# A change to a kernel

A Trainium2 kernel in raw Bass. Each change is traced through the code before it is run; then its result is given, and at the end why.

## The inputs

From the reference program:

~~~python
D_MODEL = 1024
BATCH = 1
SEQ = 512
DEPTH = 2
DEC_BATCH = 8
DEC_SEQ = 1
PAST_LEN = 4096
PAGE_SIZE = 128
N_BRANCH = 4
BR_WIDTH = D_MODEL // N_BRANCH
HEAD_DIM = 64
N_HEADS = BR_WIDTH // HEAD_DIM
RW_H = N_HEADS
RET_H = N_HEADS
GDN_H = N_HEADS
HG_H = N_HEADS
RW_LORA_W = D_MODEL // 16
RW_LORA_A = D_MODEL // 16
RW_LORA_G = D_MODEL // 8
RW_COLS = 3 * BR_WIDTH + RW_LORA_W + RW_LORA_A + RW_LORA_G
RW_GN_EPS = 64e-5
RET_COLS = 4 * BR_WIDTH
ROPE_BASE = 10000.0
GDN_CONV = 4
GDN_CONV_CH = 3 * BR_WIDTH
GDN_COLS = 4 * BR_WIDTH + 2 * GDN_H
HG_COLS = 4 * BR_WIDTH
GATE_COLS = N_BRANCH * D_MODEL
OFF_RET = RW_COLS
OFF_GDN = OFF_RET + RET_COLS
OFF_HG = OFF_GDN + GDN_COLS
OFF_GATE = OFF_HG + HG_COLS
IN_COLS = OFF_GATE + GATE_COLS
D_FF = ((8 * D_MODEL + 3 * 256 - 1) // (3 * 256)) * 256
CHUNK = 64
NORM_EPS = 1e-6
kernel_name = 'hybrid_rwkv7_retnet_gdn_hgrn2_step'
~~~

The reference program's inputs, by name, type and shape:

~~~text
x_prompt: float32 [1, 512, 1024]
x_sample: float32 [8, 1, 1024]
c_prompt: float32 [1, 1024]
c_sample: float32 [8, 1024]
state_rwkv: float32 [2, 8, 4, 64, 64]
state_rwkv_shift: float32 [2, 8, 1, 1024]
state_ret: float32 [2, 8, 4, 64, 64]
state_gdn: float32 [2, 8, 4, 64, 64]
state_gdn_conv: float32 [2, 8, 3, 768]
state_hgrn: float32 [2, 8, 4, 64, 64]
ada_w: float32 [2, 1024, 6144]
ada_b: float32 [2, 6144]
norm_mix_w: float32 [2, 1024]
w_in: float32 [2, 1024, 8200]
rw_mu: float32 [2, 1024]
rw_w0: float32 [2, 256]
rw_w2: float32 [2, 64, 256]
rw_a0: float32 [2, 256]
rw_a2: float32 [2, 64, 256]
rw_g2: float32 [2, 128, 256]
rw_k_k: float32 [2, 256]
rw_k_a: float32 [2, 256]
rw_r_k: float32 [2, 4, 64]
rw_ln_w: float32 [2, 256]
rw_ln_b: float32 [2, 256]
gdn_conv_w: float32 [2, 4, 768]
gdn_a_log: float32 [2, 4]
gdn_dt_bias: float32 [2, 4]
gdn_norm_w: float32 [2, 64]
hg_lb_logits: float32 [2, 256]
hg_norm_w: float32 [2, 256]
w_branch: float32 [2, 4, 256, 1024]
w_out: float32 [2, 1024, 1024]
norm_ffn_w: float32 [2, 1024]
w_gate_up: float32 [2, 1024, 5632]
w_down: float32 [2, 2816, 1024]
final_norm_w: float32 [1024]
~~~

## The kernel

This version passes the check below. Parts that the changes do not touch are left out, as marked.

~~~python
from contextlib import ExitStack
import numpy as np
import concourse.bass as bass
from concourse import mybir
F32 = mybir.dt.float32
F32R = mybir.dt.float32r
U8 = mybir.dt.uint8
ALU = mybir.AluOpType
ACT = mybir.ActivationFunctionType
AX_X = mybir.AxisListType.X
P128 = 128
D = 1024
KT = D // P128
SEQ, DEC = 512, 8
TT = SEQ + DEC
HALF = TT // 2
DEPTH = 2
HD = 64
CH = 128
BLK = 32
# ... lines 21 to 30 left out
HG, RW, GD, RT = range(4)
# ... lines 32 to 44 left out
CONSTS, NCONST = columns(
    ("ident", 128), ("ones", 128), ("blocks", 128), ("rot", 128), ("row0", 128), ("row64", 128), ("incl", 128),
# ... lines 47 to 50 left out
N_ADA = 6 * KT
N_ADA_FIRST = 2 * KT
ADA_STEP = 4
ADA_TILES = ADA_STEP // 2
N_COND = ADA_STEP * P128
# ... lines 56 to 61 stand in the diff
          GD: [10, 10, 8, 8, 4] + [5] * DIAGONAL,
          RT: [8, 4, 8]}
PAIR = {HG: [4] * 6, RW: [3, 3, 3, 3, 4, 4],
# ... lines 65 to 69 left out
def plan_layer():
    def gates(n):
        return [("gate", n, m) for m in range(KT)]
    def project(n):
        return [("proj", n, m) for m in range(8)] + ([("beta", n, 0)] if n == GD else [])
    def with_modulation(n, tasks):
        m = N_ADA_FIRST + ADA_STEP * sum(PARTS_BESIDE[x] for x in range(n))
        first = len(tasks) - 2 * PARTS_BESIDE[n]
        out = tasks[:first]
        for i in range(first, len(tasks), 2):
            out += [("ada", n, m), tasks[i], ("ada", n, m + ADA_TILES), tasks[i + 1], ("turn", n, m)]
# ... lines 81 to 86 left out
    for n in (HG, RW, GD, RT):
        tasks, stages, given, idle = beside[n], STAGES[n], 0, 0
        for i in range(stages):
# ... lines 90 to 94 left out
            if n == RW and i in EARLY_AFTER:
                assert ("beta", GD, 0) in tasks[:given]
                plan.append(("mix", EARLY, EARLY_AFTER[i]))
    return plan + gates(RT)
def first_modulation():
    out = []
    for m in range(0, N_ADA_FIRST, ADA_TILES):
        out.append(("ada", m))
        if m and m % ADA_STEP == 0:
            out.append(("turn", m - ADA_STEP))
    return out + [("turn", N_ADA_FIRST - ADA_STEP)]
def wall_tiles():
    tiles = [("ada", m) for m in range(N_ADA_FIRST)]
    for kind, n, m in plan_layer():
        if kind == "ada":
            tiles += [("ada", m + j) for j in range(ADA_TILES)]
        if kind in ("proj", "gate"):
# ... lines 112 to 117 left out
def beside_inner(layer):
    if layer == DEPTH - 1:
        return {f: [] for f in range(-1, FT + 1)}
    out = {f: [] for f in range(-1, FT + 1)}
    out[-1] = [("ada", 0), ("ada", 2)]
    out[0] = [("turn", 0)]
    for f, m in ((3, 4), (9, 8)):
        out[f], out[f + 2], out[f + 3] = [("ada", m)], [("ada", m + ADA_TILES)], [("turn", m)]
    out[FT] = [("ada", 12), ("ada", 14), ("turn", 12)]
    return out
def wall_uses(layer):
    tiles = wall_tiles()
    coming = {f: [("ada", m + j) for kind, m in x if kind == "ada" for j in range(ADA_TILES)]
              for f, x in beside_inner(layer).items()}
# ... lines 132 to 135 left out
def loads(uses):
    order = list(range(len(uses)))
    for i in range(ADA_TILES, len(uses)):
        if uses[i][0] != "ada" and uses[i - 1][0] == "ada":
            at = order.index(i)
            order[at - ADA_TILES:at + 1] = [i] + order[at - ADA_TILES:at]
    slot, turn, previous = {}, {}, {}
    held, times = [None] * RING, [0] * RING
    for i in order:
        r = min(range(RING), key=lambda r: -1 if held[r] is None else held[r])
        assert held[r] is None or held[r] < i and all(x is not None for x in held)
# ... lines 147 to 149 left out
        turn[i] = times[r]
    return order, slot, turn, previous
class Count:
    def __init__(self):
        self.n = {}
    def next(self, sem):
        self.n[sem.num] = self.n.get(sem.num, 0) + 1
        return self.n[sem.num]
def build(nc, xt, wall, wbranch, wsmall, params, lora, cond, consts, masks, rope, rettab, logits, fnorm, shift,
# ... lines 159 to 161 left out
    with ctx:
        def sb(name, shape, dt=F32):
            return ctx.enter_context(nc.sbuf_tensor(name, shape, dt))
# ... lines 165 to 218 left out
        S = sb("S", [P128, 2, P128])
# ... lines 220 to 237 left out
        mx = ctx.enter_context(nc.psum_tensor("mx", [P128, 4, 512], F32))
        gm = ctx.enter_context(nc.psum_tensor("gm", [P128, 2, 2, 512], F32))
# ... lines 240 to 245 left out
        H_parts, MG_parts, AF_parts = ({"hi": a, "lo": b} for a, b in ((H_hi, H_lo), (MG_hi, MG_lo), (AF_hi, AF_lo)))
# ... lines 247 to 250 left out
        def cst(name):
            a, n = CONSTS[name]
            return CN[:, a:a + n]
# ... lines 254 to 291 left out
        i64b = cst("i64").unsqueeze(1).to_broadcast([P128, 16, HD])
# ... lines 293 to 295 left out
        for name in ["weights_used", "wb_loaded0", "wb_loaded1", "gemm_done", "evac0", "evac1", "gate_used", "gate_ready",
                     "mix_done_v", "mix_done_a", "operands_v", "operands_a", "for_scalar", "for_vector",
# ... lines 298 to 304 left out
        gemm_done, evac = s["gemm_done"], [s["evac0"], s["evac1"]]
        gate_used, gate_ready = s["gate_used"], s["gate_ready"]
        mix_done_v, mix_done_a = s["mix_done_v"], s["mix_done_a"]
        operands_v, operands_a = s["operands_v"], s["operands_a"]
# ... lines 309 to 325 left out
        LG = WK[:, 0, 0, 0:2 * DEPTH].rearrange("p (l t) -> p l t", l=DEPTH)
        LE = WK[:, 0, 0, 16:16 + 2 * DEPTH].rearrange("p (l t) -> p l t", l=DEPTH)
# ... lines 328 to 331 left out
        first = first_modulation()
        first_use, product, shared = [], 0, 0
        for kind, _ in first:
            product += 1
            if kind == "ada":
                shared += 1
                first_use += [(weights_used, shared), (gemm_done, product)]
        sums_after = first.index(("ada", N_ADA_FIRST - 2 * ADA_TILES))
        with nc.Block() as blk:
            @blk.sync
            def _(sp):
                for dst, src in ((CI, cond), (CN[:, :], consts)):
                    sp.dma_start(dst, src).then_inc(cond_loaded, 16)
                for i in range(N_ADA_FIRST):
# ... lines 346 to 352 left out
                        sp.wait_ge(*first_use[i - RING])
                    sp.dma_start(ring[:, i % RING], wall[0, TILE["ada", i]]).then_inc(ring_full[i % RING], 16)
            @blk.tensor
            def _(pe):
                used, products = 0, 0
                pe.wait_ge(cond_ready, 2)
                for x, (kind, m) in enumerate(first):
                    g = products
                    products += 1
                    if g >= 2:
                        pe.wait_ge(evac[g % 2], g // 2)
                    out = gm[:, g % 2]
                    if kind == "ada":
                        for i in range(ADA_TILES):
                            pe.wait_ge(ring_full[used % RING], 16 * (used // RING + 1))
                            w = ring[:, used % RING].rearrange("p (j a) m -> p j (a m)", j=2)
                            used += 1
# ... lines 370 to 375 left out
                    else:
                        last = first.index(("ada", m + ADA_TILES))
# ... lines 378 to 384 left out
                    if x == sums_after:
                        pe.wait_ge(squares_ready, 1)
                        for hf in range(2):
                            ins = pe.matmul(mx[:, hf, 0:HALF], cst("ones"), H[:, 0, HALF * hf:HALF * (hf + 1)],
# ... lines 389 to 391 left out
            def _(dve):
# ... lines 393 to 400 left out
                dve.tensor_reduce(PICK[:, :], cst("ident").rearrange("p (c n) -> p n c", c=4), AX_X, ALU.add
# ... lines 402 to 405 left out
                for l in range(1, DEPTH):
                    step(dve.tensor_tensor(top, top, LG[:, l, :], ALU.max))
                for l in range(DEPTH):
# ... lines 409 to 411 left out
                for l in range(1, DEPTH):
# ... lines 413 to 415 left out
                step(dve.tensor_reduce(WK[:, 3, 0, 0:8].rearrange("p (h q) -> p q h", h=2),
                                       cst("ident").rearrange("p (q h x) -> p q h x", h=2, x=SBLK), AX_X, ALU.add))
                step(dve.tensor_reduce(HALVES[:, :], WK[:, 3, 0, 0:8].rearrange("p (h q) -> p h q", h=2), AX_X, ALU.add))
                for l in range(1, DEPTH):
# ... lines 420 to 427 left out
                for kind, m in first:
                    product += 1
                    if kind == "turn":
                        dve.wait_ge(gemm_done, product)
                        dve.transpose(MT9[:, :], gm[:, (product - 1) % 2, 0, 0:P128]).then_inc(evac[(product - 1) % 2], 1)
# ... lines 433 to 437 left out
                    if (kind, m) == ("turn", 0):
# ... lines 439 to 448 left out
            def _(act):
# ... lines 450 to 452 left out
                for x, (kind, m) in enumerate(first):
# ... lines 454 to 458 left out
                    if (kind, m) == ("ada", 0):
                        act.wait_ge(init_step, 2 * DEPTH + 2)
# ... lines 461 to 472 left out
        for layer in range(DEPTH):
# ... lines 474 to 535 left out
            on_scalar = {j for j, (i, _) in enumerate(splits)
# ... lines 537 to 539 left out
            for x, (kind, n, m) in enumerate(plan):
                products += 2 if kind == "gate" else kind != "mix"
                if kind == "gate" and n in (RW, GD):
# ... lines 543 to 549 left out
            def _(sp):
# ... lines 551 to 553 left out
                def load_tile(i):
                    while i in LOADS[loaded[0]:]:
                        x = LOADS[loaded[0]]
                        loaded[0] += 1
                        if PREVIOUS[x] is not None:
                            sp.wait_ge(*last_use[PREVIOUS[x]])
                        tile = TILE[uses[x]]
                        sp.dma_start(ring[:, SLOT[x]], wall[layer + 1, tile] if tile < N_ADA_FIRST else wall_l[tile]
                                     ).then_inc(ring_full[SLOT[x]], 16)
                i, b = 0, 0
                for kind, n, m in plan:
                    if kind == "proj" and (n, m) == (HG, 2):
                        sp.dma_start(wsm[:, :, :], of_layer(wsmall).rearrange("l p k n -> (l p) k n")
                                     ).then_inc(small_loaded, 16)
                    if kind == "proj" and (n, m) == (HG, 4):
                        sp.dma_start(xsave, X[:, :, :]).then_inc(x_saved, 16)
                    if kind == "ada":
                        for _ in range(ADA_TILES):
                            load_tile(i)
                            i += 1
                    if kind in ("proj", "gate"):
                        load_tile(i)
                        i += 1
                    if kind == "gate" and m % 2:
# ... lines 578 to 581 left out
                while i < len(uses):
                    if uses[i] == ("gu", 2 * RING) and layer + 1 < DEPTH:
                        sp.wait_ge(gemm_done, first_inner)
                        for dst, src in ((PR[:, :], params[layer + 1]), (LO[:, :, :], lora[layer + 1]),
                                         (SHI[:, :, :], shift[layer + 1]), (CVI[:, :, :, :], convst[layer + 1])):
# ... lines 587 to 590 left out
            def _(pool):
                zero = cst("zero").unsqueeze(2).to_broadcast([P128, 8, P128])
# ... lines 593 to 619 left out
                            pool.tensor_tensor(MG[:, m, :], MG[:, m, :], GT[:, :], ALU.add).then_inc(gate_used, 1)
                    split(j)
            @blk.tensor
# ... lines 623 to 630 stand in the diff
                    used[0] += 1
                    pe.wait_ge(ring_full[SLOT[i]], 16 * TURN[i])
                    return ring[:, SLOT[i]]
                def bank():
                    g = used[1]
                    used[1] += 1
                    if g >= 2:
                        pe.wait_ge(evac[g % 2], g // 2)
                    return gm[:, g % 2]
                def split_tile():
                    i = used[0]
                    used[0] += 1
                    pe.wait_ge(parts_ready, count.next(parts_ready))
                    return {"hi": w_hi[:, (count.n[parts_ready.num] - 1) // 2 % 2], "lo": ring_lo[:, SLOT[i]]}
                def second_half():
                    pe.wait_ge(parts_ready, count.next(parts_ready))
                def split_product(out, w, src, k, first, last):
                    for a, b in PARTS:
                        for hf in range(2):
                            ins = pe.matmul(out[:, hf, 0:HALF], w[a][:, k, :], src[b][:, k, HALF * hf:HALF * (hf + 1)],
                                            start=first and a == "lo", stop=last and a == b)
                            if last and (a, b, hf) == ("hi", "hi", 1):
                                ins.then_inc(gemm_done, 1)
                            yield ins
                def large(src, w=None, rows=P128, due=None):
                    halved = w is None
                    w = w or split_tile()
                    out = bank()
                    for k in range(KT):
                        if due:
                            due(k)
                        if halved and k == 4:
                            second_half()
                        yield from split_product(out[0:rows], w, src, k, k == 0, k == KT - 1)
                def beta():
                    pe.wait_ge(beta_split, 2)
                    yield from large(H_parts, {"hi": wsm_hi, "lo": wsm_lo}, 64)
                def gate(n, m):
                    yield from large(H_parts)
                    if m == 0:
                        pe.wait_ge(branch_ready, count.next(branch_ready))
                    if m % 2 == 0:
                        pe.wait_ge(wb_loaded[m // 2 % 2], 16 * (2 * n + m // 4 + 1))
                    out = bank()
                    for hf in range(2):
                        for k in range(2):
                            ins = pe.matmul(out[:, hf, 0:HALF], WB[:, m // 2 % 2, m % 2, k, :],
                                            Y[:, k, HALF * hf:HALF * (hf + 1)], start=k == 0, stop=k == 1)
                            if (hf, k) == (1, 1):
                                ins.then_inc(gemm_done, 1)
                            yield
                def ada(m):
                    k0 = KT // 2 * (m // ADA_TILES % 2)
                    out = bank()
                    for k in range(0, KT // 2, 2):
                        w = ring_tile().rearrange("p (j a) m -> p j (a m)", j=2)
                        for j in range(2):
                            c = (k + j) % 4 * QUARTER
                            ins = pe.matmul(out[c:c + QUARTER, 0, :], CS[:, NMOD * (k0 + k + j):NMOD * (k0 + k + j) + QUARTER], w[:, j, :], start=True,
                                            stop=True)
                            if j:
                                ins.then_inc(gemm_done if k + j == KT // 2 - 1 else weights_used, 1)
                            yield
                            yield
                def turn(rooms, m):
                    out = bank()
                    for h in range(2):
                        room = rooms[(m // ADA_TILES + h) % len(rooms)].rearrange("p (j a r) -> p a j r", j=ADA_STEP, a=4)
                        for a in range(4):
                            ins = pe.matmul(out[QUARTER * a:QUARTER * (a + 1), 0, 0:P128], PICK[:, :], room[:, a],
                                            start=h == 0, stop=h == 1)
                        if h:
                            ins.then_inc(gemm_done, 1)
                        yield
                tasks = [x for x in plan if x[0] != "mix"]
                current = [None]
                begun, finished, due = [0], [0], [0]
                may_begin, mixed = [False], set()
# ... lines 709 to 714 stand in the diff
                                  "gate": lambda: gate(n, m), "ada": lambda: ada(m), "turn": lambda: turn(AD[n], m)}[kind]()
                def may_start():
                    i = begun[0]
                    return (i < len(tasks) and may_begin[0] and (tasks[i][0] != "gate" or tasks[i][1] in mixed)
                            and sum(products_of[:i + 1]) <= sum(products_of[:due[0]]) + 2)
                def fill(most=FILL):
                    for _ in range(most):
                        if current[0] is None and may_start():
                            begin()
                        if current[0] is None:
                            break
                        if next(current[0], "end") == "end":
                            current[0] = None
                            finished[0] += 1
                def finish():
                    due[0] += 1
                    if finished[0] >= due[0]:
                        return
                    if current[0] is None:
                        begin()
                    for _ in current[0]:
                        pass
                    current[0] = None
                    finished[0] += 1
                def h_tile(k):
                    pe.wait_ge(operands_v, count.next(operands_v))
                def feature_sums():
                    for hf in range(2):
                        ins = pe.matmul(mx[:, hf, 0:HALF], cst("ones"), H[:, 0, HALF * hf:HALF * (hf + 1)],
                                        start=True, stop=True)
                    ins.then_inc(mix_done_a, 1)
                def over_pair(weights, src):
                    for t in range(2):
                        for hf in range(2):
                            ins = pe.matmul(mx[:, 2 * t + hf, 0:HALF], weights(t), src(t)[:, HALF * hf:HALF * (hf + 1)],
                                            start=True, stop=True)
                    return ins
                def head_sums(src):
                    return over_pair(lambda t: cst("blocks"), lambda t: src[:, t, :])
                def to_tokens(j, src):
                    for t in range(2):
                        for c in range(NC):
                            ins = pe.transpose(mx[:, 2 * j + t, CH * c:CH * (c + 1)], src[:, t, CH * c:CH * (c + 1)],
                                               cst("ident"))
                    return ins
                def scores(j, cp, kk, qq):
                    for t in range(2):
                        for ci in range(2):
                            for e in range(2):
                                c = slice(CH * (2 * cp + ci), CH * (2 * cp + ci + 1))
# ... lines 765 to 781 left out
                def diagonal_scores(kk, qq):
                    for t in range(2):
                        for c in range(NC):
                            for b in range(CH // BLK):
                                for e in range(2):
                                    s = slice(CH * c + BLK * b, CH * c + BLK * (b + 1))
                                    r = slice(HD * e, HD * (e + 1))
                                    x = 1280 + BLK * ((2 * e + t) * NC + c)
# ... lines 790 to 801 stand in the diff
                    operands(FILL_SHORT, operands_a)
                    for u, m, i, j in blocks():
                        ins = pe.matmul(mx[i, 1, BLK * u:BLK * (u + 1)], PRODUCT[j, u, 0:BLK], INVT[j, m, :],
                                        start=True, stop=True)
                        if i.start == 0:
                            ins = pe.matmul(mx[j, 2, BLK * u:BLK * (u + 1)], INVT[j, m, :], PRODUCT[j, u, 0:BLK],
                                            start=True, stop=True)
                    ins.then_inc(mix_done_v, 1)
                    yield
                    top, low = slice(0, 2 * BLK), slice(2 * BLK, 4 * BLK)
                    operands(FILL_SHORT)
                    for u in range(8):
                        ins = pe.matmul(mx[low, 3, HD * u:HD * (u + 1)], LT[top, u, low], TOP[top, u, :], start=True, stop=True)
                    ins.then_inc(mix_done_a, 1)
                    operands(FILL_SHORT, operands_a)
                    for u in range(8):
                        ins = pe.matmul(mx[top, 0, HD * u:HD * (u + 1)], PRODUCT[low, u, :], MT[low, u, low],
                                        start=True, stop=True)
                    ins.then_inc(mix_done_v, 1)
                    yield
                def chunk(n, c, qin, ain):
# ... lines 823 to 828 left out
                    operands(FILL_CHUNK)
                    if n in (RW, GD):
# ... lines 831 to 837 left out
                        operands(FILL_CHUNK)
# ... lines 839 to 841 left out
                        operands(FILL_CHUNK)
                    if c % 2:
                        pe.wait_ge(operands_a, count.next(operands_a))
# ... lines 845 to 851 left out
                    for t in range(2):
                        for tt, e, u, f in heads:
# ... lines 854 to 856 left out
                            if n != GD:
                                row = (2 * e + t) * NC + c % 2 if n == HG else u
                                pe.matmul(o, Vh[:, f:f + HD], kept[:, row, :], start=True, stop=False,
                                          skip_group_check=True)
                            if n in (RW, GD):
                                pe.matmul(o, U[:, f:f + HD], RB[:, u, :], start=n == GD, stop=False,
                                          skip_group_check=True)
                        ins = pe.matmul(mx[:, 2, P128 * t:P128 * (t + 1)], state[:, t, :], qin[:, t, cs], start=False,
                                        stop=True, skip_group_check=True)
                    ins.then_inc(mix_done_a, 1)
# ... lines 867 to 880 stand in the diff
                    ins.then_inc(mix_done_v, 1)
                    yield
                def rms_out():
                    operands()
# ... lines 885 to 887 left out
                def hgrn():
# ... lines 889 to 892 left out
                    operands()
# ... lines 894 to 896 left out
                    for x, lv in enumerate(ORDER):
                        operands()
# ... lines 899 to 909 left out
                    yield from samples(HG)
                    yield from rms_out()
                def rwkv():
                    yield
# ... lines 914 to 927 stand in the diff
                    operands()
                    to_tokens(0, pj(RW, 2))
                    to_tokens(1, pj(RW, 1)).then_inc(mix_done_v, 1)
                    operands()
# ... lines 932 to 934 left out
                    for _ in range(DIAGONAL):
                        yield
                    for cp in range(2):
                        operands()
# ... lines 939 to 949 stand in the diff
                    yield from samples(RW)
                    operands()
                    head_sums(WK[:, 3]).then_inc(mix_done_v, 1)
                    yield
                    operands()
                    head_sums(WK[:, 0]).then_inc(mix_done_a, 1)
# ... lines 956 to 962 stand in the diff
                    yield
                    operands()
                    over_pair(lambda t: CN[0:4, CONSTS["sel"][0] + P128 * t:CONSTS["sel"][0] + P128 * (t + 1)],
                              lambda t: AB[0:4, :]).then_inc(mix_done_v, 1)
                    operands()
# ... lines 968 to 971 left out
                    operands()
# ... lines 973 to 975 left out
                    operands()
                    for t in range(2):
                        for c in range(NC):
                            x = 2 * (t * NC + c)
                            ins = pe.matmul(mx[:, 0, x:x + 2], WK[:, 3, t, CH * c:CH * (c + 1)],
                                            cst("ident")[:, 0:P128:HD], start=True, stop=True)
                    ins.then_inc(mix_done_v, 1)
                    for t in range(2):
                        for e in range(2):
                            for b in range(CH // BLK):
                                s = slice(BLK * b, BLK * (b + 1))
                                pe.matmul(mx[s, 1, CH * (2 * e + t):CH * (2 * e + t + 1)], cst(("row0", "row64")[e])[:, s],
# ... lines 988 to 990 left out
                    for _ in range(DIAGONAL):
                        yield
                    for cp in range(2):
                        operands()
                        for t in range(2):
                            for e in range(2):
                                ins = pe.matmul(mx[:, e, 256 * t:256 * (t + 1)], cst(("row0", "row64")[e]),
                                                WK[:, 3, t, 256 * cp:256 * (cp + 1)], start=True, stop=True)
                        ins.then_inc(mix_done_v, 1)
                        yield
                        operands()
                        scores(0, cp, pj(GD, 1), pj(GD, 0))
                        scores(1, cp, pj(GD, 1), WK[:, 1]).then_inc(mix_done_v, 1)
                        yield
                        yield from inverse(cp)
                        for ci in range(2):
                            chunk(GD, 2 * cp + ci, WK[:, 6], WK[:, 5])
                            yield
                    yield from samples(GD)
# ... lines 1010 to 1019 stand in the diff
                    for cp in range(2):
                        operands()
                        scores(0, cp, pj(RT, 1), pj(RT, 0)).then_inc(mix_done_v, 1)
                        yield
                        for ci in range(2):
                            chunk(RT, 2 * cp + ci, WK[:, 2], None)
# ... lines 1026 to 1031 stand in the diff
                for kind, n, m in plan[1:]:
                    if kind == "mix" and n != EARLY:
                        next(mixers[n])
# ... lines 1035 to 1038 left out
                for m in range(KT):
                    for _ in large(MG_parts, due=None if m else (lambda k: pe.wait_ge(x_ready, k + 1))):
                        pass
                def coming(f):
                    for kind, m in inner[f]:
# ... lines 1044 to 1056 stand in the diff
                    out = bank()
                    for f in range(FT):
                        if i % 8 == 0:
# ... lines 1060 to 1062 left out
                        for a, b in PARTS:
                            for hf in range(2):
                                ins = pe.matmul(out[:, hf, 0:HALF], w[a][:, i % 8, :],
                                                AF_parts[b][:, f, HALF * hf:HALF * (hf + 1)],
# ... lines 1067 to 1073 left out
                if last:
                    for _ in ada(last[0][1]):
# ... lines 1076 to 1078 left out
                if last:
                    for _ in ada(last[1][1]):
                        pass
# ... lines 1082 to 1087 stand in the diff
                g = [0]
                def step(ins, sem=scalar_step):
                    ins.then_inc(sem, 1)
                    act.wait_ge(sem, count.next(sem))
# ... lines 1092 to 1095 left out
                def rsqrt(out, src, scale, eps, sem=for_vector):
                    step(act.activation(out, src, ACT.Ln, scale=scale, bias=cst(eps)))
                    step(act.activation(out, out, ACT.Exp, scale=-0.5), sem)
                def large_done(columns=HALF):
                    g[0] += 1
                    act.wait_ge(gemm_done, g[0])
                    return gm[:, (g[0] - 1) % 2, :, 0:columns], evac[(g[0] - 1) % 2]
# ... lines 1103 to 1107 left out
                def root_mean_square():
                    products()
                    rsqrt(h2(GT[:, :]), mx[:, 0:2, 0:HALF], 1.0 / D, "eps")
# ... lines 1111 to 1129 left out
                def samples(n):
                    step(act.activation(mark[:, :], cst("one")[0:4], ACT.Copy), for_vector)
# ... lines 1132 to 1142 left out
                def take_chunk(c, out):
                    products()
                    step(act.activation(out[:, :, CH * c:CH * (c + 1)],
                                        mx[:, 2, 0:256].rearrange("p (t i) -> p t i", t=2), ACT.Copy), operands_a)
                def inverse():
                    products()
                    for a, sem in ((BLK, scalar_step), (3 * BLK, operands_a)):
                        r = slice(a, a + BLK)
                        step(act.activation(PRODUCT[r, :, 0:BLK], mx[r, 0, 0:8 * BLK].rearrange("p (u i) -> p u i", u=8),
                                            ACT.Copy), sem)
                    yield
                    products()
                    r = slice(2 * BLK, 4 * BLK)
                    step(act.activation(PRODUCT[r, :, :], mx[r, 3, :].rearrange("p (u i) -> p u i", u=8), ACT.Copy),
                         operands_a)
                    yield
                def rms_out(n):
                    products()
                    step(act.activation(q4(WK[:, 1]), quad, ACT.Ln, scale=1.0 / HD, bias=cst("eps")))
# ... lines 1162 to 1166 left out
                def hgrn():
# ... lines 1168 to 1174 left out
                    step(act.activation(WK[:, 1], WK[:, 1], ACT.Ln, bias=cst("one")), for_vector)
# ... lines 1176 to 1378 left out
                for f in range(FT):
                    src, _ = large_done()
# ... lines 1381 to 1406 left out
            def _(dve):
# ... lines 1408 to 1412 left out
                def step(ins, sem=vector_step):
                    ins.then_inc(sem, 1)
                    dve.wait_ge(sem, count.next(sem))
                def issue(ins, sem=vector_step):
                    ins.then_inc(sem, 1)
                    count.next(sem)
# ... lines 1419 to 1426 left out
                def taken(ins, sem):
                    ins.then_inc(sem, 1)
                    dve.wait_ge(sem, (g[0] + 1) // 2)
# ... lines 1430 to 1499 left out
                def take_tokens(which, j, sem=vector_step):
                    step(dve.tensor_copy(TK[:, which].rearrange("p c t i -> p t c i"), tok4[j]), sem)
                def diagonal_inverse(n, blocks, sem):
# ... lines 1503 to 1515 left out
                    step(dve.transpose(ROWS, blocks.rearrange("p u i -> p i u").unsqueeze(2).to_broadcast(
                        [P128, BLK, 2, 4 * NC])), sem)
# ... lines 1518 to 1545 left out
                def inverse(n, cp):
                    def of_pair(x, r):
                        return x[r].rearrange("p (g c) i -> p g c i", c=NC)[:, :, 2 * cp:2 * cp + 2, :]
                    def by_unit(x, r, i):
                        return x[r, :, i].rearrange("p (g c) i -> p g c i", c=2)
                    for b in range(CH // BLK):
                        r = slice(BLK * b, BLK * (b + 1))
                        issue(dve.tensor_copy(by_unit(MT, r, r), of_pair(INVT, r)))
                        if b < 2:
                            issue(dve.tensor_copy(by_unit(TOP, r, r), of_pair(INV, r)))
                    products()
                    for a in (0, 2 * BLK):
                        r = slice(a, a + BLK)
                        issue(ts(MT[r, :, a + BLK:a + 2 * BLK], mx[r, 1, 0:8 * BLK].rearrange("p (u i) -> p u i", u=8),
                                 -1.0, None, MUL))
                    r = slice(BLK, 2 * BLK)
                    step(ts(TOP[r, :, 0:BLK], mx[r, 2, 0:8 * BLK].rearrange("p (u i) -> p u i", u=8), -1.0, None, MUL),
                         operands_v)
                    yield
                    products()
                    top, low = slice(0, 2 * BLK), slice(2 * BLK, 4 * BLK)
                    step(ts(MT[top, :, low], mx[top, 0, :].rearrange("p (u i) -> p u i", u=8), -1.0, None, MUL),
                         operands_v if n == GD else vector_step)
                    if cp:
                        step(dve.memset(mark[:, :], 0.0), state_free)
                    yield
                def chunk(n, c):
# ... lines 1573 to 1597 left out
                    sem = operands_v if c == 1 or (c == 0 and n != RW) or (c == 2 and n != RW) else vector_step
                    issue(stt(then[:, 0, :], now[:, 0, :], CD[:, 0, c:c + 1], ST[:, 0, :], MUL, ADD))
                    step(stt(then[:, 1, :], now[:, 1, :], CD[:, 1, c:c + 1], ST[:, 1, :], MUL, ADD),
                         sem)
# ... lines 1602 to 1803 left out
                def gdn():
# ... lines 1805 to 1842 left out
                    rows, heads = (flat[:, x:x + 512].rearrange("p (u i) -> p u i", i=BLK) for x in (512, 1280))
# ... lines 1844 to 1928 left out
                def add_square(k, sem=vector_step):
                    step(tt(H[:, 0, :], H[:, 0, :], H[:, k, :], ADD), sem)
# ... lines 1931 to 1982 left out
                def split_inner(f, sem):
                    from_scalar()
                    step(tt(AF_lo[:, f, :], AT[:, f % 2, :], AF_hi[:, f, :].bitcast(F32), SUB), sem)
# ... lines 1986 to 2011 left out
        with nc.Block() as blk:
            @blk.vector
            def _(dve):
# ... lines 2015 to 2018 left out
            def _(sp):
# ... lines 2020 to 2078 left out
def kernel(**inputs):
# ... lines 2080 to 2094 left out
    ada = a["ada_w"].reshape(DEPTH, KT // 2, 2, P128, N_ADA // ADA_STEP, N_COND).transpose(0, 4, 1, 3, 2, 5)
    ada = ada.reshape(DEPTH, N_ADA, P128, 8, P128)
# ... lines 2097 to 2102 left out
    for i, (kind, m) in enumerate(wall_tiles()):
# ... lines 2104 to 2143 left out
        args.append(nc.dram_tensor(name, x.shape, mybir.dt.from_np(x.dtype), kind="ExternalInput").ap())
# ... lines 2145 to 2147 left out
        args.append(nc.dram_tensor(name, shape, F32, kind="ExternalOutput").ap())
# ... lines 2149 to 2160 left out
~~~

## The check

Each version is built for the chip and then run in the instruction-level simulator with its race detector on. The run must end, and the outputs must be finite and agree with the reference within bounds. A version can fail by a data race, a semaphore race, a deadlock, NaN or inf, wrong values, a read of memory that it has not written, or a refusal by the build. The simulator fills memory that was never written with NaN and refuses most reads of bytes that still belong to an earlier tile.

## Change 1, to the kernel above

~~~diff
--- before.py
+++ after.py
@@ -56,6 +56,11 @@
 QUARTER = P128 // 4
 FILL, FILL_SHORT, FILL_CHUNK = 30, 12, 8
 PARTS = (("lo", "hi"), ("hi", "lo"), ("hi", "hi"))
+AT_START, AT_END, AT_FFN_NORM, AT_INNER = 14, 6, 22, 7
+AT_TASK = {("ada", 0, 18): 24, ("ada", 0, 20): 3, ("proj", 1, 2): 25, ("proj", 2, 0): 15, ("proj", 2, 2): 20,
+           ("proj", 2, 5): 7, ("gate", 1, 1): 35, ("gate", 1, 3): 26, ("proj", 3, 1): 15, ("proj", 3, 6): 8,
+           ("turn", 3, 44): 6, ("gate", 0, 4): 7}
+AT_SAMPLES = {0: (0, 0), 1: (24, 5), 2: (0, 5), 3: (2, 0)}
 PARTS_BESIDE = {HG: 4, RW: 2, GD: 0, RT: 2}
 DIAGONAL = 5
 BEFORE = {HG: [12, 8, 8, 8, 8], RW: [7, 11, 7, 12, 10, 10, 8, 8] + [5] * DIAGONAL,
@@ -623,8 +628,12 @@
             def _(pe):
                 count = Count()
                 used = [0, 0]
-                def operands(most=FILL, sem=operands_v):
+                def keep_busy(n):
+                    for _ in range(n):
+                        pe.matmul(gm[:, used[1] % 2, 1, HALF:HALF + P128], cst("blocks"), cst("ident"), start=True, stop=True)
+                def operands(most=FILL, sem=operands_v, busy=0):
                     fill(most)
+                    keep_busy(busy)
                     pe.wait_ge(sem, count.next(sem))
                 def ring_tile():
                     i = used[0]
@@ -709,6 +718,7 @@
                 products_of = [2 if x[0] == "gate" else 1 for x in tasks]
                 def begin():
                     kind, n, m = tasks[begun[0]]
+                    keep_busy(AT_TASK.get((kind, n, m), 0))
                     begun[0] += 1
                     first = begun[0] == 1
                     current[0] = {"proj": lambda: large(H_parts, due=h_tile if first else None), "beta": beta,
@@ -790,12 +800,12 @@
                                     ins = pe.matmul(flat[BLK * b:BLK * (b + 1), x:x + BLK], kk[r, t, s], qq[r, t, s],
                                                     start=True, stop=True)
                     return ins
-                def inverse(cp):
+                def inverse(cp, busy=0):
                     def blocks():
                         for u in range(8):
                             for a in (0, 2 * BLK):
                                 yield u, u // 2 * NC + 2 * cp + u % 2, slice(a, a + BLK), slice(a + BLK, a + 2 * BLK)
-                    operands(FILL_SHORT)
+                    operands(FILL_SHORT, busy=busy)
                     for u, m, i, j in blocks():
                         ins = pe.matmul(mx[j, 0, BLK * u:BLK * (u + 1)], LT[i, u, j], INV[i, m, :], start=True, stop=True)
                     ins.then_inc(mix_done_a, 1)
@@ -867,14 +877,14 @@
                     if c % 2:
                         operands(FILL_SHORT, operands_a)
                 def samples(n):
-                    operands()
+                    operands(busy=AT_SAMPLES[n][0])
                     for j in ([0, 1] if n in (RW, GD) else [1]):
                         for k in range(2):
                             x = (TA, TB)[j][:, 8 * k:8 * k + 8, :].rearrange("p b v -> p (b v)")
                             ins = pe.matmul(mx[:, 2 * j + k, :], cst("blocks"), x, start=True, stop=True)
                     ins.then_inc(mix_done_v, 1)
                     yield
-                    operands()
+                    operands(busy=AT_SAMPLES[n][1])
                     for k in range(2):
                         x = TA[:, 8 * k:8 * k + 8, :].rearrange("p b v -> p (b v)")
                         ins = pe.matmul(mx[:, k, :], cst("blocks"), x, start=True, stop=True)
@@ -914,14 +924,14 @@
                     yield
                     yield
                     for k, t in ((0, 6), (1, 6), (2, 7)):
-                        operands(FILL, operands_a)
+                        operands(FILL, operands_a, busy=0 if k else 8)
                         over_pair(lambda tt: LO[:, k, P128 * tt:P128 * (tt + 1)],
                                   lambda tt: PJ[:, 1, t, :]).then_inc(mix_done_a, 1)
                     yield
                     operands()
                     head_sums(WK[:, 4]).then_inc(mix_done_a, 1)
                     yield
-                    operands()
+                    operands(busy=21)
                     head_sums(WK[:, 4]).then_inc(mix_done_v, 1)
                     yield
                     yield
@@ -939,11 +949,11 @@
                         scores(0, cp, pj(RW, 1), WK[:, 6])
                         scores(1, cp, WK[:, 1], WK[:, 6]).then_inc(mix_done_v, 1)
                         yield
-                        operands()
+                        operands(busy=4 if cp else 21)
                         scores(0, cp, pj(RW, 1), WK[:, 0])
                         scores(1, cp, WK[:, 1], WK[:, 0]).then_inc(mix_done_v, 1)
                         yield
-                        yield from inverse(cp)
+                        yield from inverse(cp, 4 if cp else 0)
                         for ci in range(2):
                             chunk(RW, 2 * cp + ci, WK[:, 6], WK[:, 0])
                             yield
@@ -956,7 +966,7 @@
                     yield
                     yield
                 def gdn():
-                    operands()
+                    operands(busy=22)
                     head_sums(WK[:, 0]).then_inc(mix_done_a, 1)
                     operands(sem=operands_a)
                     head_sums(WK[:, 1]).then_inc(mix_done_a, 1)
@@ -1010,10 +1020,10 @@
                     yield from rms_out()
                 def retention():
                     for j in range(2):
-                        operands()
+                        operands(busy=0 if j else 24)
                         over_pair(lambda t: cst("rot"), lambda t: pj(RT, j)[:, t, :]).then_inc(mix_done_v, 1)
                         yield
-                    operands()
+                    operands(busy=9)
                     to_tokens(0, pj(RT, 2))
                     to_tokens(1, WK[:, 3]).then_inc(mix_done_v, 1)
                     yield
@@ -1026,6 +1036,7 @@
                             yield
                     yield from samples(RT)
                     yield from rms_out()
+                keep_busy(AT_START)
                 finish()
                 may_begin[0] = True
                 mixers = {HG: hgrn(), RW: rwkv(), GD: gdn(), RT: retention()}
@@ -1044,13 +1055,17 @@
                         for _ in ada(m) if kind == "ada" else turn(AD_COMING, m):
                             pass
                 coming(-1)
+                if layer + 1 == DEPTH:
+                    keep_busy(AT_FFN_NORM)
                 pe.wait_ge(operands_v, count.next(operands_v))
                 feature_sums()
+                keep_busy(AT_FFN_NORM)
                 for m in range(2 * FT):
                     for _ in large(H_parts, due=None if m else h_tile):
                         pass
                     if m % 2:
                         coming(m // 2)
+                keep_busy(AT_INNER)
                 pe.wait_ge(x_ready, KT + 1)
                 i, w = 0, None
                 for m in range(KT):
@@ -1082,6 +1097,7 @@
                     pe.wait_ge(evac[(used[1] - 1) % 2], (used[1] + 1) // 2)
                     for _ in turn(AD_COMING, last[2][1]):
                         pass
+                    keep_busy(AT_END)
             @blk.scalar
             def _(act):
                 count = Count()
~~~

### Trace

1. Hunks in diff order.
 - Constants: `AT_START, AT_END, AT_FFN_NORM, AT_INNER = 14, 6, 22, 7`, dict `AT_TASK`, dict `AT_SAMPLES`. These are Python only.
 - `keep_busy(n)`: n matmuls into `gm[:, used[1] % 2, 1, HALF:HALF + P128]` from `cst("blocks")` and `cst("ident")`, with no semaphore. `operands` gains `busy`.
 - `begin()`: `keep_busy` before a task from `AT_TASK`.
 - `inverse(cp, busy=0)`: its first `operands` takes `busy`.
 - `samples(n)`: two `operands` take `AT_SAMPLES[n]`.
 - `rwkv`: busy 8 (k=0), 21, 21 or 4, and `inverse(cp, 4 if cp else 0)`.
 - `gdn`: 22. `retention`: 24 at j=0, then 9.
 - Before the first `finish()`: `keep_busy(AT_START)`.
 - Feed-forward part: 22 before and 22 after `feature_sums` (the first only in the last layer), then 7.
 - After the last turn, inside a branch: `keep_busy(AT_END)`.

2. Shape and legality. `TT = 520`, so `HALF = 260`, and the output columns are 260..387, 128 fp32 inside the 512 of one bank. The index `[.., used[1] % 2, 1, ..]` is legal for a `[P128, 2, 2, 512]` tensor. Both operands are 128x128 SBUF slices; `("ident", 128)` is printed in `CONSTS`, and so is `("blocks", 128)`. The output is PSUM in F32, and M is 128. The form is that of `head_sums`, and nothing here gives the build cause to refuse.

3. Are the operands written before the first read? `CN` is filled by `sp.dma_start(dst, src).then_inc(cond_loaded, 16)` in the first block. Earlier PE work there, the sums at `sums_after`, already reads `cst("ones")` from the same tensor. The layer blocks come after that block, so `keep_busy(14)` reads initialized constants.

4. Do the padding columns overlap a real result? `split_product` writes `out[:, hf, 0:HALF]`, columns 0..259. `gate` writes the same range. `ada` writes `out[c:c + QUARTER, 0, :]`, which is bank half 0. `turn` writes `out[..., 0, 0:P128]`, half 0. The printed reader is `gm[:, (g[0] - 1) % 2, :, 0:columns]` with default 260. A caller passing a larger `columns` for ada products may exist among lines left out; it would then read ada results. Such a slice over both halves could also name padding columns, but ada data stand in half 0 only, so no useful value would come from half 1. Result bytes are untouched.

5. Does `start=True` clear the bits of an open group? The Trainium skill's PSUM page states that the first-matmul flag clears bits over the whole 2 KiB bank in the quadrants written, leaving data. `bank()` reads `g = used[1]`, then increments it. With product g=0 open, `used[1]` is 1 and padding goes to `gm[:, 1]`, while the open group is in `gm[:, 0]`. With g=5 open, `used[1]` is 6 and padding goes to index 0, while the group is in index 1. A half-done `large` suspended by `fill` is always at `(used[1] - 1) % 2`.

6. The gate takes two banks. First `yield from large(H_parts)` takes g, then `out = bank()` takes g+1. If suspended inside the second product, `used[1]` is g+2 and padding lands at g%2, whose group was closed by `stop=last and a == b`. If suspended inside the first, padding lands in the other index. In `begin()`, `keep_busy` comes before the generator is built; `may_start` is asked only with `current[0] is None`, and `finish` calls `begin` only under the same test. No open group is hit.

7. Can padding bits spoil the next real product? It begins with `start=first and a == "lo"` at k=0. Within the bank for hf=1 that is one matmul, which clears the bank again and overwrites. `turn` and `ada` in half 0 are in a separate bank. `gate` begins with `start=k == 0`. Values are unaffected. For `beta`, 64 rows are started; quadrants 2 and 3 keep set bits at columns 260..387, and the next full-height product starts afresh.

8. Semaphores. `keep_busy` neither increments nor waits, and does not alter `used` or `count`. The `operands` call still takes exactly one `count.next(sem)`, after `fill(most)` as before. `mix_done_*`, `gemm_done` and `evac` totals are unchanged. `operands(FILL, operands_a, busy=0 if k else 8)` keeps its position arguments. No cycle is added and no wait can be met early: increments still hang on the same matmuls, and the skill's TensorE page says matmuls start and complete in program order.

9. Names and keys. `AT_SAMPLES` has keys 0..3, and `HG, RW, GD, RT = range(4)`. `AT_TASK` uses `.get(..., 0)`. `keep_busy` is defined before `operands` in the same `pe` function. Both `inverse` calls are legal: rwkv's passes `4 if cp else 0`, gdn's uses the default.

10. The bank's previous reader. Is it ordered against the padding? Take products 0 and 1 complete and `used[1] = 2`. Padding writes `gm[:, 0, 1, 260:388]`. The reader of product 0 takes `gm[:, 0, :, 0:260]` and increments `evac[0]`. The wait that orders PE after it, `pe.wait_ge(evac[g % 2], g // 2)`, stands in `bank()`, which runs only after `keep_busy`. `may_start` lets PE run two products ahead of `due`, so product g-2 can be unread when `operands(busy=21)` pads. At `AT_INNER` the same holds with the last two `2 * FT` products. No printed wait closes it.

11. Consequence of step 10. The byte ranges are disjoint: columns 0..259 read, 260..387 written, and clearing bits leaves data. A byte-wise race check sees no shared bytes. The skill's PSUM page warns that a TensorE write and a ScalarE or VectorE read of one bank and quadrant at the same time raise a collision on the chip even at disjoint columns. So this is a real hazard there, and a bank-wide detector would report it. The printed lines do not fix which granularity the detector uses.

12. Remaining places. `keep_busy(AT_START)` runs with `used = [0, 0]`, before any product of the block has a reader; the block boundary separates the last layer's readers. `keep_busy(AT_END)` after the last `turn` pads the other index with no product open. The `AT_FFN_NORM` padding around `feature_sums` leaves `mx` alone, and `ins.then_inc(mix_done_a, 1)` is attached inside `feature_sums`.

13. Weighing. Values, bit state, semaphore counts, operand legality and initialization all close. The single open point is the unguarded share of a PSUM bank with the evacuation of product g-2. The riskiest access is the padding write in `operands(busy=...)`; by bytes it is closed by `HALF:HALF + P128` against `0:HALF`, by bank it is not closed. The forecast leans to a pass on the disjoint bytes, with a data race by bank conflict as the clear alternative.

Verdict before the run: it passes the check (chance of passing: 60 in 100).

### Result

The version failed with a data race.

~~~text
PsumBankConflict: PSUM bank conflict (core 0): Activation READ(gm) and the earlier PE WRITE(gm) both use PSUM bank 7, partitions 0-31, and nothing orders them: the earlier instruction is PE instruction #603 and engine Activation is only synchronized with PE instructions through #592.
Prior Instruction I-2059 :  PE Matmult out=[dt.float32@gm_set+1796:[[2048, 128], [1, 128]]] in=[dt.float32@CN_set:[[1372, 128], [1, 128]], dt.float32@CN_set+256:[[1372, 128], [1, 128]]] start_tensor_calc=True stop_tensor_calc=True tile_size=(128, 128) tile_position=(0, 0) 
Current Instruction I-10958 : ACT Activation wait:S[gemm_done]>=12 out=[dt.float32@PJ_54_set+4680:[[8320, 128], [1, 520]]] in=[dt.float32@gm_set+1024:[[2048, 128], [512, 2], [1, 260]], 0, 1, 0] func=ActivationFunctionType.Copy  update:S[evac1]++1
~~~

## Trying a fix

Step 10 found this fault. gm_set+1796 is 1024+512+260, so PE #603 pads `gm[:, 1, 1, HALF:]` before `bank()` waits. ACT reads product 12 there and increments evac1. Padding needs that evac wait, but in `operands` only for a product already due, lest it deadlock.

~~~diff
--- before.py
+++ after.py
@@ -630,9 +630,12 @@
                 used = [0, 0]
                 def keep_busy(n):
+                    if n and used[1] >= 2:
+                        pe.wait_ge(evac[used[1] % 2], used[1] // 2)
                     for _ in range(n):
                         pe.matmul(gm[:, used[1] % 2, 1, HALF:HALF + P128], cst("blocks"), cst("ident"), start=True, stop=True)
                 def operands(most=FILL, sem=operands_v, busy=0):
                     fill(most)
-                    keep_busy(busy)
+                    if used[1] - 2 < sum(products_of[:due[0]]):
+                        keep_busy(busy)
                     pe.wait_ge(sem, count.next(sem))
                 def ring_tile():
~~~

Each padding run now follows the evacuation of the last product in its bank, with the count that `bank()` uses. Elsewhere that wait only comes earlier. In `operands`, padding is dropped when the bank holds a product not yet due, whose reader may need the coming mix result. The remaining risk is a deadlock at `operands` or at the first `AT_FFN_NORM`, if left-out readers evacuate later than the plan suggests; `fill` already relies on the same order. Chance of passing: 84 in 100.

The patched version passed the check.

The run confirms the evacuation wait and shows no deadlock in the simulator; the patched version was not run on a chip. The patch cures the fault but gives up each `operands` padding whose bank holds a product not yet due; no run tested that guard alone. The try's "Elsewhere that wait only comes earlier" is false for `AT_END`, where it repeats one already taken. The readers' order rests on left-out lines.

## Why change 1 failed

The message's test goes by bank and partitions, not by bytes. Before the change every printed PE write of `gm` in the layer blocks stood behind `bank()`, whose wait `pe.wait_ge(evac[g % 2], g // 2)` puts each new product after the last evacuation of its bank. The padding took the index without the wait.

The Trainium skill's PSUM page gives the rule for the chip: a TensorE write that overlaps in time with another engine's read of the same bank and quadrant raises `PSUM_COLLISION`, even at disjoint columns, and the read can return wrong data.

The trace in hindsight. Step 10 found the fault: "No printed wait closes it." Steps 11 and 13 then set it aside, saying the printed lines "do not fix which granularity the detector uses" and closing by bytes. Step 11 itself cited the PSUM page's rule for disjoint columns. An unordered read in the same bank should have decided for a failure.

Step 6 closed a pad at `g%2` because that group was stopped. A stopped group may still be unread, so its evacuation needed testing too. Step 12 cleared the `AT_FFN_NORM` pads because they leave `mx` alone, though their target was `gm`, whose reader was not checked. Its `AT_END` conclusion holds, but for a reason it omitted: the printed wait `pe.wait_ge(evac[(used[1] - 1) % 2], (used[1] + 1) // 2)` before the last `turn` covers the bank padded afterwards.

To carry over. When dummy matmuls are added to a double-buffered PSUM tensor, compute the bank each one hits and find the wait that orders it after that bank's last evacuation; disjoint columns in one bank and quadrant do not replace that wait.
